# A change to a kernel

A Trainium2 kernel in raw Bass. Each change is traced through the code before it is run; then its result is given, and at the end why.

## The inputs

From the reference program:

~~~python
D_MODEL = 1024
BATCH = 1
SEQ = 1024
DEPTH = 1
DEC_BATCH = 1
DEC_SEQ = 64
PAST_LEN = 512
CHUNK = 64
D_LRU = 512
N_LRU_HEADS = 8
LRU_HEAD_DIM = D_LRU // N_LRU_HEADS
CONV_WIDTH = 4
LRU_C = 8.0
D_S5 = 512
S5_GROUP = 16
N_S5_GROUPS = D_S5 // S5_GROUP
S5_STATE = 64
D_MIX = D_LRU + D_S5
D_IN = 2 * D_LRU + D_S5
PEER_HEADS = 8
PEER_NKEYS = 128
PEER_EXPERTS = PEER_NKEYS * PEER_NKEYS
PEER_DQ = 256
PEER_TOPK = 16
PEER_BLOCK = 256
EPS = 1e-6
kernel_name = "hybrid_rglru_s5_peer_stream_step"
~~~

The reference program's inputs, by name, type and shape:

~~~text
x_prompt: float32 [1, 1024, 1024]
x_sample: float32 [1, 64, 1024]
cache_conv: float32 [1, 1, 3, 512]
state_lru: float32 [1, 1, 512]
state_s5_re: float32 [1, 1, 32, 64]
state_s5_im: float32 [1, 1, 32, 64]
c_prompt: float32 [1, 1024]
c_sample: float32 [1, 1024]
w_ada: float32 [1, 1024, 6144]
b_ada: float32 [1, 6144]
norm1: float32 [1, 1024]
norm2: float32 [1, 1024]
w_in: float32 [1, 1024, 1536]
conv_w: float32 [1, 4, 512]
conv_b: float32 [1, 512]
lru_wa: float32 [1, 8, 64, 64]
lru_ba: float32 [1, 512]
lru_wx: float32 [1, 8, 64, 64]
lru_bx: float32 [1, 512]
lru_lam: float32 [1, 512]
s5_a_re: float32 [1, 32, 64]
s5_a_im: float32 [1, 32, 64]
s5_log_dt: float32 [1, 32]
s5_b_re: float32 [1, 32, 64, 16]
s5_b_im: float32 [1, 32, 64, 16]
s5_c_re: float32 [1, 32, 16, 64]
s5_c_im: float32 [1, 32, 16, 64]
s5_d: float32 [1, 512]
s5_w_glu: float32 [1, 512, 512]
s5_b_glu: float32 [1, 512]
gn_lru: float32 [1, 512]
gn_s5: float32 [1, 512]
w_out: float32 [1, 1024, 1024]
peer_wq: float32 [1, 1024, 2048]
peer_keys: float32 [1, 8, 2, 128, 128]
peer_u: float32 [1, 16384, 1024]
peer_v: float32 [1, 16384, 1024]
norm_f: float32 [1024]
~~~

## The kernel

This version passes the check below. Parts that the changes do not touch are left out, as marked.

~~~python
from contextlib import ExitStack
import concourse.bass as bass
from concourse import mybir
F32 = mybir.dt.float32
F32R = mybir.dt.float32r
U32 = mybir.dt.uint32
ALU = mybir.AluOpType
ACT = mybir.ActivationFunctionType
AX = mybir.AxisListType
P = 128
DM = 1024
DK = DM // P
SEQ, DSEQ = 1024, 64
NT = SEQ + DSEQ
L = 8
NC, NCS = SEQ // L, DSEQ // L
DL = 512
ML = DL // P
DIN = 3 * DL
CW = 4
LRU_C = 8.0
G, GS, SP = 32, 16, 64
PAIRS = G // 2
HEADS, TOPK, NKEYS = 8, 16, 128
NTILE = 9
EPS = 1e-6
SLOTS = NC + 1 + NCS + 1
SFLAT = PAIRS * SLOTS
CHUNKS = [(0, 3, 384), (3, 3, 384), (6, 2, 320)]
NS = 4
NSC = NS * P
ND = NT - NSC
NB = ND // 64
DCHUNKS = [(0, 5, 320), (5, 4, 256)]
NROWS = P * P
STEPS = NS * P // 8
TWO_PI = 6.283185307179586
MAGIC = 12582912.0
NEG = -3.0e38
NLINK = 20
NCAND = 4 * 16 + 12 * 4
PACK = {}
_at = 0
for _n, _w in (("cT", 16), ("norm1", 8), ("norm2", 8), ("conv_w", 16), ("conv_b", 4), ("ba", 4), ("bx", 4),
               ("lam", 4), ("bglu", 4), ("gnl", 4), ("gns", 4), ("h0", 4), ("cache", 12), ("are", 16), ("aim", 16),
               ("ldt", 16), ("s0re", 16), ("s0im", 16), ("bre", 256), ("bim", 256), ("cre", 256), ("cim", 256),
               ("wa", 512), ("wx", 512)):
    PACK[_n] = (_at, _at + _w)
    _at += _w
NPACK = _at
ARENA = 49936
PRM = 49936
W1 = NC + 1 + NCS
NMOD = 32
X0, HT, WZ, WU = 0, 9216, 17920, 26112
WADA = (9216, 13312, 30208, 34304)
OC, K0, XR, TMP1152, JUNK0, BADA = 38400, 17920, 43008, 43008, 44160, 47360
BBW, PWW, PWR, DDG, TMP256 = 48112, 48624, 48912, 49168, 49680
EE, XRTMP, UT_, US_, U8_ = 0, 4416, 30464, 34848, 26112
VV, T1, T2, MD = (4416, 6624), 35360, 43008, 45216
XAP, XAS, XC, GA, TT = 26112, 8832, 0, 43760, 26112
RG, IG, TG, HS, YL = 9216, 13568, 17920, 0, 17920
WGLU, MODB = 22272, (35360, 4416, 6464)
MROW, MROW0, GYT, YS5, SQ = 38400, 17920, 26112, 34848, (9216, 13568)
WOUT, X1, MT, JUNK3 = (4416, 39200), 22272, 31488, 32512
G1B, G2B = 43760, 45808
XN2, H2T = 0, 9216
IALL, PICK, WQ, KEYS, QT, SB, WK = 17920, 21376, 27136, 31232, 33280, 35456, 37760
CAND, CW2, D1, D0 = 38016, 40320, 42624, 44928
TURN = (4608, 5632, 6656, 7680, 23296, 24320, 47232, 48256)
HHI, HLO, RING, UR, UH, YSP, GATE, UVI, HROW = 0, 4608, 9216, 17408, 19456, 21504, 25600, 26112, 27136
PQ, CB, ITR = 9216, 31232, 47616
YB, WR, CBD, VR = 31232, 35840, 40448, 42752
XL, NF, JUNK4, G2L = 0, 17408, 18432, 19456
def trunk(nc, A, O):
    with ExitStack() as ctx:
        def sb(name, shape, dt=F32):
            return ctx.enter_context(nc.sbuf_tensor(name, shape, dt))
        def sem(name):
            return ctx.enter_context(nc.semaphore(name))
        base = nc.sbuf_base
        base += -base % 32
        arena = sb("arena", [P, ARENA + NPACK])
        def placed(name, off, n):
            return nc.alloc_sbuf_tensor_at(name, [P, n], F32, offset=base + 4 * off)
        h2_buf, wq_buf = placed("h2", H2T, 8704), placed("wq", WQ, 4096)
        turn_buf = [placed(f"u_turn{b}", at, 1024) for b, at in enumerate(TURN)]
        u_in_buf, v_in_buf, c_in_buf = placed("u_raw", UR, 2048), placed("v_rows", VR, 8192), placed("c_raw", CBD, 2304)
        w_in_buf, y_sum_buf = placed("w", WR, 4608), placed("y_sum", YB, 4608)
        ring_buf, h_rows, y_rows = placed("ring", RING, 8192), placed("h_rows", HROW, 4096), placed("y_rows", YSP, 4096)
        gates = placed("gates", GATE, 512)
        x1_buf, norm_f_buf = placed("x1", XL, 9216), placed("norm_f", NF, 1024)
        square_buf, g2_buf = placed("square", JUNK4, 1024), placed("g2_row", G2L, 1024)
        def rounded(name, off, n):
            return nc.alloc_sbuf_tensor_at(name, [P, n], F32R, offset=base + 4 * off)
        h_hi, h_lo = rounded("h_hi", HHI, 4608), rounded("h_lo", HLO, 4608)
        u_hi, u_lo = rounded("u_hi", UH, 2048), rounded("u_lo", UR, 2048)
        prm = placed("prm", PRM, NPACK)
        ident = sb("ident", [P, P])
        ones = sb("ones", [P, 1])
        iota = sb("iota", [P, P])
        mcol = sb("mcol", [P, 48, 2])
        csil = sb("csil", [P, 16])
        a1 = sb("a1", [P, DK, 2])
        a2 = sb("a2", [P, DK, 2])
        s5c = sb("s5c", [P, 24, PAIRS])
        ssq = sb("ssq", [P, 4 * NTILE])
        lrc = sb("lrc", [P, 24])
        fin = sb("fin", [P, 72])
        rms3 = sb("rms3", [P, 30])
        rms4 = sb("rms4", [P, 30])
        ps = [ctx.enter_context(nc.psum_tensor(f"ps{i}", [P, 512], F32)) for i in range(8)]
        coef = nc.dram_tensor("coef_dram", (64, P, NB, 2, 64), F32, kind="Internal").ap()
        u_table = nc.dram_tensor("u_table", (NROWS, DM), F32, kind="Internal").ap()
        k0d = nc.dram_tensor("k0_dram", (GS, 4096), F32, kind="Internal").ap()
        yd = nc.dram_tensor("y_dram", (8, GS, 4, L, W1), F32, kind="Internal").ap()
        g2d = nc.dram_tensor("g2_dram", (P, DM), F32, kind="Internal").ap()
        x1d = nc.dram_tensor("x1_dram", (P, 9216), F32, kind="Internal").ap()
        def ar(off, n, parts=P):
            return arena[0:parts, off:off + n]
        def seg(buf, off, n, parts=P):
            return buf[0:parts, off:off + n]
        def par(name, parts=P):
            return prm[0:parts, PACK[name][0]:PACK[name][1]]
        ddg = ar(DDG, DL, GS)
# ... lines 126 to 130 left out
        at = PICK
# ... lines 132 to 141 left out
        def iall(a, n, t0, nt, h):
            v = ar(IALL + 1152 * a + P * t0, P * nt, n).rearrange("p (t j) -> p t j", t=nt)
            return v[:, :, bass.ds(TOPK * h, TOPK)]
        def itc(a, b, n, k):
            return ar(ITR + ND * a, ND)[:, bass.ds(64 * b + n, k)]
# ... lines 147 to 149 left out
        def slot(n):
            return seg(ring_buf, 1024 * n, 1024)
        S = {}
        def s(name):
            if name not in S:
                S[name] = sem(name)
            return S[name]
        plan, where = [], {}
        def jobs(stage, n, who):
            for i in range(n):
                where[stage, i] = len(plan)
                plan.append(who(i) if callable(who) else who)
# ... lines 162 to 185 left out
        def empties(upto, e):
            return sum(p == e for p in plan[:upto])
        def bank_for(pe, stage, i):
            j = where[stage, i]
            if j >= 8:
                pe.wait_ge(emptied[plan[j - 8]], empties(j - 7, plan[j - 8]))
            return ps[j % 8]
        def filled(eng, stage, i):
            j = where[stage, i]
            eng.wait_ge(bank_full, j + 1)
            return ps[j % 8]
        def stage_emptied(eng, stage, n=None):
            upto = where[stage, (n or n_stage[stage]) - 1] + 1
            for e in ("act", "dve"):
                if empties(upto, e):
                    eng.wait_ge(emptied[e], empties(upto, e))
        block = ctx.enter_context(nc.Block())
        def group(q, e):
            return 8 * (q // 2) + 2 * e + q % 2
        def y_groups(q):
            return [2 * n + q // 6 for n in range(3 * (q % 6), min(3 * (q % 6) + 3, PAIRS))]
        ut = ar(UT_, G * W1).rearrange("p (g n) -> p g n", g=G)
        def cols(t):
            return (t * P, P) if t < 8 else (SEQ, DSEQ)
# ... lines 210 to 225 left out
        def _(sp):
            def load(dst, src, name, n=16):
                sp.dma_start(dst, src).then_inc(s(name), n)
            load(prm[:, :], A["pack"], "params_in")
            load(ar(BADA, P, 48), A["b_ada"][0].rearrange("(j p) -> j p", p=P), "b_ada_in")
# ... lines 231 to 256 left out
            def load_mod(n):
                load(ar(MODB[n % 3], 2048).rearrange("p (k n) -> p k n", k=8),
                     wv[:, :, 2048 + 256 * n:2048 + 256 * n + 256], f"w_ada_in{n % 3}")
# ... lines 260 to 264 left out
            for j in range(L):
                load(tv[GS * j:GS * j + GS, :, GS * j:P], kv[:, :, 0:P - GS * j], "toeplitz_in")
            sp.wait_ge(bank_full, where["z", 23] + 1)
            load(ar(WGLU, 2048).rearrange("p (k n) -> p k n", k=4), A["w_glu"].rearrange("(k p) n -> p k n", p=P),
                 "w_glu_in")
            sp.wait_ge(bank_full, where["y", 11] + 1)
            sp.wait_ge(s("fin_ready"), 1)
            load_mod(1)
            load_mod(2)
            for n in range(3, NMOD // 2):
                if n % 2 == 0:
                    sp.wait_ge(bank_full, where["modB", (n - 3) // 2] + 1)
                else:
                    sp.wait_ge(s("mod_done"), (n - 3) // 2 + 1)
                load_mod(n)
            stage_emptied(sp, "y")
            sp.wait_ge(s("fin_ready"), 2)
            sp.dma_start(O["fin"], fin[:, :]).then_inc(s("states_out"), 16)
            stage_emptied(sp, "modT")
            for half in range(2):
                load(ar(WOUT[half], 4096).rearrange("p (k n) -> p k n", k=4),
                     A["w_out"][512 * half:512 * half + 512].rearrange("(k p) n -> p k n", p=P), "w_out_in")
            stage_emptied(sp, "g1")
            sp.dma_start(g2d, ar(G2B, 1024)).then_inc(s("g2_out"), 16)
            sp.wait_ge(s("ys5_ready"), ML)
            load(ar(X1, 8192).rearrange("p (k d) -> p k d", k=8), A["xp"], "x_again_in")
            load(ar(X1 + 8192, 1024, DSEQ), A["xs"], "x_again_in")
            sp.wait_ge(s("g2_out"), 16)
            sp.wait_ge(s("x1_ready"), NTILE)
            sp.dma_start(x1d[:, 0:8192], ar(X1, 8192)).then_inc(s("x1_out"), 16)
            sp.dma_start(x1d[0:DSEQ, 8192:9216], ar(X1 + 8192, 1024, DSEQ)).then_inc(s("x1_out"), 16)
            sp.wait_ge(s("x1_out"), 32)
            stage_emptied(sp, "h2T")
            load(ar(KEYS, 2048), A["keys"], "keys_in")
            for h in range(2):
                load(seg(wq_buf, 2048 * h, 2048), A["wq"][h], f"wq_in{h}")
            for r in range(5):
                load(turn_buf[r][:, :], A["ut"][r], f"ut_in{r}")
            def turn_table(i, first=False, last=False):
                for r in range(32):
                    b = r % 8
                    sp.wait_ge(s("ut_moved"), 64 * i + 2 * r + 2)
                    sp.dma_start(u_table[bass.ds(4096 * i + P * r, P), :], turn_buf[b][:, :]).then_inc(
                        s(f"table_out{b}"), 16)
                    if not (last and r >= 27):
                        b = (r + 5) % 8
                        if not (first and r < 3):
# ... lines 312 to 323 left out
            def store_block(b, buf):
                sp.wait_ge(s("c_moved"), 16 * b + 16)
                sp.dma_start(coef[:, :, bass.ds(b, 1), :, :].rearrange("g p b e n -> p g (b e n)"),
                             ar(CB + 8192 * buf, 8192).rearrange("p (g n) -> p g n", g=64)).then_inc(
                    s(f"coef_out{buf}"), 16)
# ... lines 329 to 339 left out
            def load_u(t, e):
                sp.wait_ge(s("s_bank_full"), 4 * t + 2 * e - 2)
                load(seg(u_in_buf, 1024 * e, 1024), A["ut"][bass.ds(2 * t + e, 1)].rearrange("t p n -> (t p) n"),
                     f"u_in{e}")
            def load_c(t, u):
                load(seg(c_in_buf, 1152 * u, 1152), coef[bass.ds(t, 1)].rearrange("t p b e n -> (t p) (b e n)"),
                     f"c_in{u}")
            def load_v(t, r):
                load(seg(v_in_buf, 2048 * r, 2048), A["vt"][bass.ds(t, 1)].rearrange("t p n -> (t p) n"), f"v_in{r}")
            def load_step(t, r, first=False):
                load_u(t, 0)
                sp.wait_ge(s("w_weighed"), 4 * t - 4)
                load_c(t, r % 2)
                load_u(t, 1)
                if not first:
                    sp.wait_ge(s("v_bank_full"), 8 * t - 8 * (r % 2) - 16)
                load_v(t, r)
# ... lines 357 to 381 left out
        def _(pool):
# ... lines 383 to 396 left out
                def lk(ins):
                    cnt[0] += 1
                    ins.then_inc(s("decode_chain"), 1)
                    pool.wait_ge(s("decode_chain"), 11 * h + cnt[0])
# ... lines 401 to 434 left out
            def u_rest_of(t, e):
                o = 1024 * e
                pool.wait_ge(s(f"u_hi_ready{e}"), t + 1)
                nc.gpsimd.tensor_tensor(u_lo[:, o:o + 1024], seg(u_in_buf, o, 1024),
                                        u_hi[:, o:o + 1024].bitcast(F32), ALU.subtract).then_inc(
                    s(f"u_lo_ready{e}"), 1)
            def u_rest(t):
                for e in range(2):
                    u_rest_of(t, e)
            pool.wait_ge(s("picksT_moved"), 6)
            u_rest(0)
            v_table = A["vt"].rearrange("t p (e d) -> (t p e) d", e=2)
            def gather(n, table, at):
                nc.gpsimd.indirect_dma_start(
                    out=slot(n), out_offset=None, in_=table,
                    in_offset=bass.IndirectOffsetOnAxis(ap=uvi[:, at:at + 1], axis=0)).then_inc(s(f"ring_in{n}"), 16)
            def u_row(g, p):
                if 8 * g + p >= 4:
                    pool.wait_ge(s("u_rows_done"), 8 * g + p - 3)
                gather(2 * (p % 4), u_table, 16 * g + p)
            def v_row(g, p):
                if 8 * g + p >= 4:
                    pool.wait_ge(s("v_rows_done"), 8 * g + p - 3)
                gather(2 * (p % 4) + 1, v_table, 16 * g + 8 + p)
# ... lines 459 to 469 left out
        def _(pe):
            mm = nc.tensor.matmul
            full = lambda ins: ins.then_inc(bank_full, 1)
            pe.wait_ge(s("csil_ready"), 1)
            cs = csil[:, :].rearrange("p (k s) -> p k s", s=2)
# ... lines 475 to 478 left out
            for n in range(4):
# ... lines 480 to 484 left out
                full(last)
            def rows_to_columns(stage, rows_of, at, n_cols):
                stage_emptied(pe, rows_of)
                b = bank_for(pe, stage, 0)
                for n in range(n_cols):
                    last = mm(b[:, 2 * n:2 * n + 2], ar(at + P * n, P, 2), ident[0:2, 0:2], start=True, stop=True)
                full(last)
            rows_to_columns("modA", "mod", MROW0, 16)
            def turn(stage, nd, src, srcs):
                for j in range(nd):
                    for q in range(3):
                        b = bank_for(pe, stage, 3 * j + q)
                        if q < 2:
                            for t in range(4):
                                last = nc.tensor.transpose(b[:, P * t:P * t + P], src(4 * q + t, j), ident[:, :])
                        else:
                            last = nc.tensor.transpose(b[:, 0:DSEQ], srcs(j), ident[0:DSEQ, 0:DSEQ])
                        full(last)
# ... lines 503 to 597 left out
            for q in range(6):
                b = bank_for(pe, "g1", q)
                for n in range(4):
                    j = (16 if q < 4 else 40) + 4 * (q % 2) + n
                    g = q // 2 % 2
                    last = mm(b[:, P * n:P * n + P], mcol[:, j, g:g + 1].to_broadcast([P, P]), ident[:, :],
                              start=True, stop=True)
                full(last)
            pe.wait_ge(s("gy_in"), 16 * 8)
            pe.wait_ge(s("w_glu_in"), 16)
            w = ar(WGLU, 2048).rearrange("p (k n) -> p k n", k=4)
            def token_sums(half):
                for t in range(NTILE):
                    c0, n = cols(t)
                    last = mm(ps[where["rms", 0] % 8][0:n, 9 * half + t:9 * half + t + 1], ar(SQ[half] + c0, n),
                              ones[:, :], start=True, stop=True)
                return last
            for m in range(ML):
                if m == ML - 1:
                    bank_for(pe, "rms", 0)
                    pe.wait_ge(s("sums_ready"), 1)
                    token_sums(0)
                for q, (k0, nk, width) in enumerate(CHUNKS):
                    b = bank_for(pe, "glu", 3 * m + q)
                    for k in range(4):
                        last = mm(b[:, 0:width], w[:, k, P * m:P * m + P], ar(GYT + NT * k + P * k0, width),
                                  start=k == 0, stop=k == 3)
                    full(last)
            pe.wait_ge(s("sums_ready"), 2)
            full(token_sums(1))
            pe.wait_ge(s("halves_scaled"), 2)
            pe.wait_ge(s("w_out_in"), 32)
            w = [ar(at, 4096).rearrange("p (k n) -> p k n", k=4) for at in WOUT]
            for t in range(NTILE):
                c0, n = cols(t)
                for nh in range(2):
                    for half, src in enumerate((YL, YS5)):
                        b = bank_for(pe, "mix", 4 * t + 2 * nh + half)
                        for k in range(4):
                            last = mm(b[0:n, :], ar(src + NT * k + c0, n), w[half][:, k, 512 * nh:512 * nh + 512],
                                      start=k == 0, stop=k == 3)
                        full(last)
            pe.wait_ge(s("xn2_ready"), NTILE)
            turn("h2T", 8, lambda t, j: ar(XN2 + 1024 * t + P * j, P), lambda j: ar(XN2 + 8192 + P * j, P, DSEQ))
            stage_emptied(pe, "h2T")
            h2 = seg(h2_buf, 0, 8704).rearrange("p (k n) -> p k n", k=8)
            pe.wait_ge(s("keys_in"), 16)
            def query(hd, hb, i, c, chunks, first=False):
                w = seg(wq_buf, 2048 * hb + 1024 * c, 1024).rearrange("p (k n) -> p k n", k=8)
                if c == 0 and 0 in chunks:
                    pe.wait_ge(s(f"wq_in{hb}"), 16 * i + 16)
                for q in chunks:
                    k0, nk, width = CHUNKS[q]
                    if not (first and c == 0):
                        pe.wait_ge(s("q_moved"), 3 * (2 * hd + c) + q - 2)
                    for k in range(8):
                        last = mm(ps[q][:, 0:width], w[:, k, :], h2[:, k, P * k0:P * k0 + width],
                                  start=k == 0, stop=k == 7)
                    last.then_inc(s("q_full"), 1)
            def key_scores(hd, c, first=False):
                if c == 0:
                    pe.wait_ge(s("kbuf_ready"), hd + 1)
                pe.wait_ge(s("q_moved"), 3 * (2 * hd + c) + 3)
                if not (first and c == 0):
                    pe.wait_ge(s("s_moved"), 2 * hd + c)
                for t in range(NTILE):
                    c0, n = cols(t)
                    last = mm(ps[3 + t // 4][0:n, P * (t % 4):P * (t % 4) + P], ar(QT + NT * c + c0, n),
                              kbuf[:, c, :], start=True, stop=True)
                last.then_inc(s("s_full"), 1)
            def turn_tiles(hd, rs, first=False):
                for r in rs:
                    pe.wait_ge(s(f"ut_in{r % 8}"), 32 * hd + 16 * (r // 8) + 16)
                    for half in range(2):
                        if not (first and r == 0):
                            pe.wait_ge(s("ut_moved"), 32 * hd + 2 * r + half - 1)
                        for k in range(4):
                            last = nc.tensor.transpose(ps[6 + half][:, P * k:P * k + P],
                                                       seg(turn_buf[r % 8], 512 * half + P * k, P), ident[:, :])
                        last.then_inc(s("ut_full"), 1)
# ... lines 678 to 719 left out
            def coef_block(b, first):
                for g in range(8):
                    pe.wait_ge(s("rows_ready"), 8 * b + g + 1)
                    if g % 2:
                        pe.wait_ge(s("i1_rows_ready"), 4 * b + g // 2 + 1)
                    if not (first and g < 4):
                        pe.wait_ge(s("c_moved"), 16 * b + 2 * g - 6)
                    for j in range(8):
                        bank = ps[2 * (g % 4) + j // 4][:, :].rearrange("p (i n) -> p n i", n=4)
                        last = mm(bank[:, j % 4, :], ar(PQ + 2048 * (g % 4) + P * j, P),
                                  ar(PQ + 2048 * (g % 4) + 1024 + P * j, P), start=True, stop=True)
                    last.then_inc(s("c_full"), 1)
# ... lines 732 to 753 left out
            def values(g, wp, m, first=False):
                d, (c0, nb, width) = m // 2, DCHUNKS[m % 2]
                if not (first and m < 4):
                    pe.wait_ge(s("y_added"), 16 * g + m - 3)
                for n in range(4):
                    r, e = 2 * wp + n // 2, n % 2
                    ow = 2304 * wp + 1152 * (n // 2) + ND * e + 64 * c0
                    last = mm(ps[4 + m % 4][:, 0:width], seg(v_in_buf, 2048 * r + 1024 * e + P * d, P),
                              seg(w_in_buf, ow, width), start=n == 0, stop=n == 3)
                last.then_inc(s("v_bank_full"), 1)
            def turn_step(k, r, first=False):
                wp, u = 1 - r // 2, r % 2
                g = 2 * k + (r // 2 - 1)
                for j in range(4):
                    scores(4 * k + r, j)
                    if u == 0 and j == 0:
                        for n in range(2):
                            pe.wait_ge(s(f"v_in{2 * wp + n}"), 16 * k + 16 * (r // 2))
                        pe.wait_ge(s("w_weighed"), 16 * k + 8 * (r // 2))
                    for m in (8 * u + 2 * j, 8 * u + 2 * j + 1):
                        values(g, wp, m, first)
# ... lines 775 to 799 left out
        def _(act):
            av = nc.scalar.activation
            done = lambda ins: ins.then_inc(emptied["act"], 1)
            act.wait_ge(s("params_in"), 32)
            av(csil[:, :], par("cT"), ACT.Sigmoid).then_inc(s("csig_ready"), 1)
            av(s5c[:, 0, :], par("ldt"), ACT.Exp).then_inc(s("s5_dt_ready"), 1)
            act.wait_ge(s("s5_lrdt_ready"), 1)
            av(s5c[:, 3, :], s5c[:, 1, :], ACT.Exp).then_inc(s("s5_mag_ready"), 1)
# ... lines 808 to 816 left out
            def mod_row(n):
                b = filled(act, "mod", n)
                done(nc.scalar.copy(ar(MROW0 + 512 * n, 512, 2), b[0:2, :]))
            mod_row(0)
            act.wait_ge(s("x_in"), 32)
            for t in range(NTILE):
                n = cols(t)[1]
                if t:
                    act.wait_ge(s("ssq1"), t)
                av(ar(JUNK0, 1024, n), ar(X0 + 1024 * t, 1024, n), ACT.Square, accum_out=ssq[0:n, t:t + 1]).then_inc(
                    s("ssq1"), 1)
            act.wait_ge(s("mean_squares_ready"), 2)
# ... lines 829 to 896 left out
                done(av(ut[:, gs[0]:gs[-1] + 1:2, :], b[:, 0:W1 * len(gs)].rearrange("p (g n) -> p g n", n=W1),
                        ACT.Gelu_apprx_tanh))
            act.wait_ge(emptied["act"], empties(where["y", 11] + 1, "act"))
            for k in range(L):
                act.dma_start(yd.rearrange("m i j k n -> i j m k n")[:, :, :, k],
                              ut[GS * k:GS * k + GS].rearrange("p (j m) n -> p j m n", m=8)).then_inc(s("y_stored"), 16)
            act.wait_ge(s("y_stored"), 16 * L)
            gy = ar(GYT, 4352).rearrange("p (j n) -> p j n", j=4)
            yv = yd.rearrange("m i j k n -> (m i) j k n")
            with nc.allow_non_contiguous_dma(reason="eight columns of each group"):
                for j in range(4):
                    act.dma_start(gy[:, j, 0:SEQ].rearrange("p (k c) -> p k c", k=L), yv[:, j, :, 0:P]).then_inc(
                        s("gy_in"), 16)
                    act.dma_start(gy[:, j, SEQ:NT].rearrange("p (k c) -> p k c", k=L), yv[:, j, :, P + 1:W1]).then_inc(
                        s("gy_in"), 16)
            for q in range(8):
                b = filled(act, "modB", q)
                done(nc.scalar.copy(ar(MROW + 512 * q, 512, 2), b[0:2, :]))
            act.wait_ge(s("yl_ready"), 1)
            for q in range(6):
                b = filled(act, "g1", q)
                done(nc.scalar.copy(ar(G1B + 512 * q if q < 4 else G2B + 512 * (q - 4), 512), b[:, :]))
            av(ar(SQ[0], 4352), ar(YL, 4352), ACT.Square).then_inc(s("sq_ready"), 1)
            def square_of_s5(m):
                act.wait_ge(s("ys5_ready"), m + 1)
                av(ar(SQ[1] + NT * m, NT), ar(YS5 + NT * m, NT), ACT.Square).then_inc(s("sq_ready"), 1)
            for m in range(ML):
                for q, (k0, nk, width) in enumerate(CHUNKS):
                    b = filled(act, "glu", 3 * m + q)
                    done(av(ar(YS5 + NT * m + P * k0, width), b[:, 0:width], ACT.Sigmoid, bias=par("bglu")[:, m:m + 1]))
                if m:
                    square_of_s5(m - 1)
            square_of_s5(ML - 1)
            act.wait_ge(s("mean_squares_ready"), 4)
            av(ssq[:, 0:16], ssq[:, 18:34], ACT.Sqrt).then_inc(s("roots_ready"), 1)
            av(ssq[0:DSEQ, 16:18], ssq[0:DSEQ, 34:36], ACT.Sqrt).then_inc(s("roots_ready"), 1)
            for t in range(NTILE):
                n = cols(t)[1]
                act.wait_ge(s("x1_ready"), t + 1)
                if t:
                    act.wait_ge(s("ssq3"), t)
                else:
                    act.wait_ge(s("ssq1"), NTILE)
                av(ar(JUNK3, 1024, n), ar(X1 + 1024 * t, 1024, n), ACT.Square, accum_out=rms3[0:n, t:t + 1]).then_inc(
                    s("ssq3"), 1)
            act.wait_ge(s("mean_squares_ready"), 6)
            av(rms3[:, 20:28], rms3[:, 10:18], ACT.Sqrt).then_inc(s("roots_ready"), 1)
            av(rms3[0:DSEQ, 28:29], rms3[0:DSEQ, 18:19], ACT.Sqrt).then_inc(s("roots_ready"), 1)
            act.wait_ge(s("a2_ready"), 1)
            modulated(act, "act", "h2T", h2_buf, a2, 24)
            act.wait_ge(s("keys_in"), 16)
            def softmax_exp(h):
                act.wait_ge(s("softmax_in"), h + 1)
                av(smx[:, 0:8, :], smx[:, 0:8, :], ACT.Exp)
                av(smx[0:DSEQ, 8, :], smx[0:DSEQ, 8, :], ACT.Exp).then_inc(s("softmax_exp"), 1)
            def table_moves(h, rs):
                for r in rs:
                    for half in range(2):
                        act.wait_ge(s("ut_full"), 32 * h + 2 * r + half + 1)
                        nc.scalar.copy(seg(turn_buf[r % 8], 512 * half, 512), ps[6 + half][:, :]).then_inc(
                            s("ut_moved"), 1)
# ... lines 958 to 961 left out
                def q_moves(c, qs):
                    for q in qs:
                        act.wait_ge(s("q_full"), 3 * (2 * h + c) + q + 1)
                        width = CHUNKS[q][2]
                        nc.scalar.copy(ar(QT + NT * c + 384 * q, width), ps[q][:, 0:width]).then_inc(s("q_moved"), 1)
                def s_moves(c):
                    act.wait_ge(s("s_full"), 2 * h + c + 1)
                    if not first:
                        act.wait_ge(s("scores_read"), 2 * h + c - 1)
                    for half in range(2):
                        nc.scalar.copy(ar(SB + 1152 * c + 512 * half, 512), ps[3 + half][:, :])
                    nc.scalar.copy(ar(SB + 1152 * c + 1024, P, DSEQ), ps[5][0:DSEQ, 0:P]).then_inc(s("s_moved"), 1)
# ... lines 974 to 1005 left out
            def u_first(t, e):
                act.wait_ge(s(f"u_in{e}"), 16 * t + 16)
                nc.scalar.copy(u_hi[:, 1024 * e:1024 * e + 1024], seg(u_in_buf, 1024 * e, 1024)).then_inc(
                    s(f"u_hi_ready{e}"), 1)
            def first_rows(b, g):
                at = PQ + 2048 * (g % 4)
                for j in range(8):
                    last = av(ar(at + P * j, P), iota[:, :], ACT.Square, scale=-1.0, bias=itc(0, b, 8 * g + j, 1))
                last.then_inc(s("i1_squares_ready"), 1)
                act.wait_ge(s("i1_squares_ready"), 4 * b + g // 2 + 1)
                rows = ar(at, 1024)
                av(rows, rows, ACT.Relu, scale=-1.0, bias=ones[:, :]).then_inc(s("i1_rows_ready"), 1)
# ... lines 1018 to 1064 left out
            def square_of(t):
                n = cols(t)[1]
                act.wait_ge(s("x2_done"), t + 1)
                if t:
                    act.wait_ge(s("ssq4"), t)
                else:
                    act.wait_ge(s("ssq3"), NTILE)
                av(seg(square_buf, 0, 1024, n), seg(x1_buf, 1024 * t, 1024, n), ACT.Square,
                   accum_out=rms4[0:n, t:t + 1]).then_inc(s("ssq4"), 1)
# ... lines 1074 to 1090 left out
        def _(dve):
            V = nc.vector
            chain = [0]
            def link(ins):
                chain[0] += 1
                ins.then_inc(s("dve_chain"), 1)
                dve.wait_ge(s("dve_chain"), chain[0])
            def tt(o, a, b, op):
                return V.tensor_tensor(o, a, b, op)
            def ts(o, a, x, y, op0, op1=None):
                return V.tensor_scalar(o, a, x, y, op0, op1) if op1 is not None else V.tensor_scalar(o, a, x, None, op0)
            done = lambda ins: ins.then_inc(emptied["dve"], 1)
            C = lambda i: s5c[:, i, :]
            dve.wait_ge(s("csig_ready"), 1)
            tt(csil[:, :], csil[:, :], par("cT"), ALU.mult).then_inc(s("csil_ready"), 1)
            dve.wait_ge(s("s5_dt_ready"), 1)
            tt(C(1), C(0), par("are"), ALU.mult).then_inc(s("s5_lrdt_ready"), 1)
            link(tt(C(2), C(0), par("aim"), ALU.mult))
            link(ts(lrc[:, 16:20], par("lam"), -1.0, None, ALU.mult))
            tt(lrc[:, 0:4], par("lam"), lrc[:, 16:20], ALU.max).then_inc(s("lam_abs_ready"), 1)
            dve.wait_ge(s("lam_exp_ready"), 1)
            ts(lrc[:, 8:12], lrc[:, 4:8], 1.0, None, ALU.add).then_inc(s("lam_w_ready"), 1)
            dve.wait_ge(s("lam_w_ready"), 1)
            link(ts(lrc[:, 20:24], lrc[:, 8:12], 1.0, None, ALU.is_equal))
# ... lines 1115 to 1123 left out
            link(ts(lrc[:, 20:24], lrc[:, 12:16], LRU_C / 2, None, ALU.mult))
            ts(lrc[:, 16:20], lrc[:, 12:16], -LRU_C, None, ALU.mult).then_inc(s("lam_ready"), 1)
            for f in range(2):
                ph, t = C(7 + 4 * f), C(5)
# ... lines 1128 to 1157 left out
            def b3(v, shape):
                return v.unsqueeze(2).to_broadcast(shape)
            def cmul(o_re, o_im, a_re, a_im, b_re, b_im, t1, neg=False, flag=None):
                tt(o_re, a_re, b_re, ALU.mult)
                link(tt(t1, a_im, b_im, ALU.mult))
# ... lines 1163 to 1188 left out
            for k in range(L):
                link(V.tensor_copy(pwr[:, :, :, k], pw[:, :, :, L - 1 - k]))
            def rnorm(src, mid, root, n8, ns, width, nth):
                ts(mid[:, 0:n8], src[:, 0:n8], 1.0 / width, EPS, ALU.mult, ALU.add).then_inc(s("mean_squares_ready"), 1)
                ts(mid[0:DSEQ, n8:n8 + ns], src[0:DSEQ, n8:n8 + ns], 1.0 / width, EPS, ALU.mult, ALU.add).then_inc(
                    s("mean_squares_ready"), 1)
                dve.wait_ge(s("roots_ready"), 2 * nth)
                link(V.reciprocal(root[:, 0:n8], root[:, 0:n8]))
                link(V.reciprocal(root[0:DSEQ, n8:n8 + ns], root[0:DSEQ, n8:n8 + ns]))
# ... lines 1198 to 1215 left out
            for t in range(NTILE):
                n = cols(t)[1]
                x = ar(X0 + 1024 * t, 1024, n)
                ts(x, x, ssq[0:n, 18 + t:19 + t], None, ALU.mult).then_inc(s("xn_ready"), 1)
            def mod_columns(stage, j0, nj):
                b = filled(dve, stage, 0)
                m = mcol[:, j0:j0 + nj, :]
                dve.wait_ge(emptied["dve"], empties(where[stage, 0], "dve"))
                done(tt(m, b[:, 0:2 * nj].rearrange("p (j s) -> p j s", s=2), m, ALU.add))
                dve.wait_ge(emptied["dve"], empties(where[stage, 0] + 1, "dve"))
            def one_plus(dst, sc0, norm, name):
                link(ts(dst[:, :, :], mcol[:, sc0:sc0 + 8, :], 1.0, None, ALU.add))
                tt(dst[:, :, :], dst[:, :, :], par(norm).unsqueeze(2).to_broadcast([P, 8, 2]), ALU.mult).then_inc(
                    s(name), 1)
            mod_columns("modA", 0, 16)
# ... lines 1231 to 1234 left out
            E = [ar(EE + SFLAT * r, SFLAT).rearrange("p (a n) -> p a n", a=PAIRS) for r in range(2)]
# ... lines 1236 to 1256 left out
            for m in range(ML):
                V.memset(ar(XAP + 1027 * m, 3), 0.0).then_inc(s("xa_clear"), 1)
                V.tensor_copy(ar(XAS + 67 * m, 3), par("cache")[:, 3 * m:3 * m + 3]).then_inc(s("xa_clear"), 1)
            stage_emptied(dve, "v")
            for r, name in enumerate(("s0re", "s0im")):
# ... lines 1262 to 1307 left out
            for m in range(ML):
# ... lines 1309 to 1311 left out
                                            op0=ALU.add, op1=ALU.mult))
                link(tt(ar(IG + o, NT), ar(IG + o, NT), ar(TG + o, NT), ALU.mult))
                V.tensor_tensor_scan(ar(HS + o, SEQ), ar(RG + o, SEQ), ar(IG + o, SEQ), 0.0, ALU.mult, ALU.add)
                link(V.tensor_tensor_scan(ar(HS + o + SEQ, DSEQ), ar(RG + o + SEQ, DSEQ), ar(IG + o + SEQ, DSEQ),
                                          par("h0")[:, m:m + 1], ALU.mult, ALU.add))
                V.tensor_copy(fin[:, 64 + m:65 + m], ar(HS + o + SEQ - 1, 1))
                last = V.tensor_copy(fin[:, 68 + m:69 + m], ar(HS + o + NT - 1, 1))
                if m == ML - 1:
                    last.then_inc(s("fin_ready"), 1)
                tk = lambda off, n: ar(off, n).rearrange("p (c k) -> p k c", k=L)
                ct = lambda off, n: ar(off, n).rearrange("p (k c) -> p k c", k=L)
                tt(ct(YL + o, SEQ), tk(HS + o, SEQ), tk(GA + o, SEQ), ALU.mult)
                last = tt(ct(YL + o + SEQ, DSEQ), tk(HS + o + SEQ, DSEQ), tk(GA + o + SEQ, DSEQ), ALU.mult)
            last.then_inc(s("yl_ready"), 1)
            dve.wait_ge(s("yl_ready"), 1)
            mod_columns("modT", 16, NMOD)
            one_plus(a2, 32, "norm2", "a2_ready")
            def summed(half, m):
                total = ar(SQ[half], NT)
                add = tt(total, total, ar(SQ[half] + NT * m, NT), ALU.add)
                if m < ML - 1:
                    link(add)
                else:
                    add.then_inc(s("sums_ready"), 1)
            def scaled(src, name, m):
                x = ar(src + NT * m, NT)
                return ts(x, x, par(name)[:, m:m + 1], None, ALU.mult)
            dve.wait_ge(s("sq_ready"), 1)
            for m in range(1, ML):
                summed(0, m)
            for m in range(ML):
                last = scaled(YL, "gnl", m)
            last.then_inc(s("halves_scaled"), 1)
            dve.wait_ge(s("gy_in"), 16 * 8)
            for m in range(ML + 1):
                if m < ML:
                    stage_emptied(dve, "glu", 3 * m + 3)
                    y = ar(YS5 + NT * m, NT)
                    tt(y, y, ar(GYT + NT * m, NT), ALU.mult).then_inc(s("ys5_ready"), 1)
                if m:
                    dve.wait_ge(s("sq_ready"), m + 1)
                    if m > 1:
                        summed(1, m - 1)
                    last = scaled(YS5, "gns", m - 1)
            last.then_inc(s("halves_scaled"), 1)
            b = filled(dve, "rms", 0)
            for half in range(2):
                V.tensor_copy(ssq[:, 8 * half:8 * half + 8], b[:, 9 * half:9 * half + 8])
                last = V.tensor_copy(ssq[0:DSEQ, 16 + half:17 + half], b[0:DSEQ, 9 * half + 8:9 * half + 9])
# ... lines 1361 to 1365 left out
            for t in range(NTILE):
                n, g = cols(t)[1], t // 8
                for nh in range(2):
                    m0, m1 = ar(MT + 512 * nh, 512, n), ar(X1 + 1024 * t + 512 * nh, 512, n)
                    rl = ssq[0:n, t:t + 1] if t < 8 else ssq[0:n, 16:17]
                    rs = ssq[0:n, 8 + t:9 + t] if t < 8 else ssq[0:n, 17:18]
                    b = filled(dve, "mix", 4 * t + 2 * nh)
                    done(ts(m0, b[0:n, :], rl, None, ALU.mult))
                    dve.wait_ge(emptied["dve"], empties(where["mix", 4 * t + 2 * nh] + 1, "dve"))
                    b = filled(dve, "mix", 4 * t + 2 * nh + 1)
                    done(V.scalar_tensor_tensor(out=m0, in0=b[0:n, :], scalar=rs, in1=m0, op0=ALU.mult, op1=ALU.add))
                    dve.wait_ge(emptied["dve"], empties(where["mix", 4 * t + 2 * nh + 1] + 1, "dve"))
                    link(tt(m0, m0, ar(G1B + 1024 * g + 512 * nh, 512, n), ALU.mult))
                    last = tt(m1, m1, m0, ALU.add)
# ... lines 1380 to 1384 left out
            for t in range(NTILE):
                n = cols(t)[1]
                ts(ar(XN2 + 1024 * t, 1024, n), ar(X1 + 1024 * t, 1024, n), rms3[0:n, 20 + t:21 + t], None,
                   ALU.mult).then_inc(s("xn2_ready"), 1)
            dve.wait_ge(s("a2_ready"), 1)
            modulated(dve, "dve", "h2T", h2_buf, a2, 24)
            stage_emptied(dve, "h2T")
# ... lines 1392 to 1394 left out
                def lk(ins):
                    cnt[0] += 1
                    ins.then_inc(s("pick_chain"), 1)
                    dve.wait_ge(s("pick_chain"), NLINK * h + cnt[0])
# ... lines 1399 to 1513 left out
            tt(h_lo[:, :].rearrange("p (k n) -> p k n", k=8),
               seg(h2_buf, 0, 8704).rearrange("p (k n) -> p k n", k=8)[:, :, NSC:NT],
               h_hi[:, :].rearrange("p (k n) -> p k n", k=8).bitcast(F32), ALU.subtract).then_inc(s("h_split"), 1)
            dve.wait_ge(s("h_split"), 2)
            dve.wait_ge(s("picksT_moved"), 6)
# ... lines 1519 to 1543 left out
            def dot(g, u, p):
                dve.wait_ge(s(f"ring_in{2 * (p % 4)}"), 32 * g + 16 * (p // 4) + 16)
                row = slot(2 * (p % 4))
                V.scalar_tensor_tensor(out=row, in0=row, scalar=1.0, in1=h_rows[:, bass.ds(1024 * tile_of[0], 1024)],
                                       op0=ALU.mult, op1=ALU.mult, accum_out=dots[:, u, p:p + 1]).then_inc(
                    s("u_rows_done"), 1)
            def weights_of(g, u):
                dve.wait_ge(s("acts_ready"), g + 1)
                tt(acts[:, u, :], acts[:, u, :], gates[:, bass.ds(8 * g, 8)], ALU.mult).then_inc(s("pick_weights"), 1)
                dve.wait_ge(s("pick_weights"), g + 1)
            def add_row(g, u, p, first=False):
                dve.wait_ge(s(f"ring_in{2 * (p % 4) + 1}"), 32 * g + 16 * (p // 4) + 16)
                if not (first and p == 0):
                    dve.wait_ge(s("v_rows_done"), 8 * g + p)
                y = y_rows[:, bass.ds(1024 * tile_of[1], 1024)]
                V.scalar_tensor_tensor(out=y, in0=slot(2 * (p % 4) + 1), scalar=acts[:, u, p:p + 1], in1=y,
                                       op0=ALU.mult, op1=ALU.add).then_inc(s("v_rows_done"), 1)
            def add_up(t, m, first=False):
                c0, nb, width = DCHUNKS[m % 2]
                dve.wait_ge(s("v_bank_full"), 16 * t + m + 1)
                if not first:
                    dve.wait_ge(s("y_added"), 16 * t + m - 15)
                y = seg(y_sum_buf, ND * (m // 2) + 64 * c0, width)
                tt(y, ps[4 + m % 4][:, 0:width], y, ALU.add).then_inc(s("y_added"), 1)
            def u_rest(t, e):
                o = 1024 * e
                dve.wait_ge(s(f"u_hi_ready{e}"), t + 1)
                tt(u_lo[:, o:o + 1024], seg(u_in_buf, o, 1024), u_hi[:, o:o + 1024].bitcast(F32),
                   ALU.subtract).then_inc(s(f"u_lo_ready{e}"), 1)
            def dve_step(k, r, first=False, early=False, last=False):
                t, u = 4 * k + r, r % 2
# ... lines 1575 to 1612 left out
            def sparse_sum(t):
                dve.wait_ge(s("v_rows_done"), P * (t + 1))
                y = seg(y_rows, 1024 * t, 1024)
                link(tt(y, y, g2_buf[:, :], ALU.mult))
                x = seg(x1_buf, 1024 * t, 1024)
                tt(x, y, x, ALU.add).then_inc(s("x2_done"), 1)
            def scaled_out(t):
                n = cols(t)[1]
                x = seg(x1_buf, 1024 * t, 1024, n)
                V.scalar_tensor_tensor(out=x, in0=x, scalar=rms4[0:n, 20 + t:21 + t], in1=seg(norm_f_buf, 0, 1024, n),
                                       op0=ALU.mult, op1=ALU.mult).then_inc(s("y_ready"), 1)
# ... lines 1624 to 1662 left out
_ROWS = {"pack": (P, NPACK), "b_ada": (2, 6 * DM), "ddiag": (GS, DL), "w_ada": (DM, 6 * DM), "xp": (P, L, DM),
         "xs": (DSEQ, DM), "w_in": (DM, DIN), "w_glu": (DL, DL), "w_out": (DM, DM), "keys": (P, 2048),
         "wq": (HEADS, P, 2048), "ut": (P, P, DM), "vt": (64, P, 2048), "norm_f": (P, DM)}
_OUTS = {"yp": (P, L, DM), "ys": (DSEQ, DM), "conv_p": (P, ML, 3), "conv_s": (P, ML, 3), "fin": (P, 72)}
def kernel(**inputs):
# ... lines 1668 to 1671 left out
    def chan(a):
        return a.reshape(a.shape[0], -1, P).transpose(2, 1, 0)
    def pairs(a):
        a = a.reshape((PAIRS, 2, SP) + a.shape[2:])
        return np.moveaxis(a, 0, 2).reshape((P, PAIRS) + a.shape[3:])
    def heads(a):
        out = np.zeros((P, ML, P), a.dtype)
        for h in range(8):
            o = 64 * (h % 2)
            out[o:o + 64, h // 2, o:o + 64] = a[h]
        return out
# ... lines 1683 to 1694 left out
    data = {
        "pack": np.concatenate([cols[n].reshape(P, -1) for n in PACK], axis=1),
        "b_ada": np.broadcast_to(v["b_ada"], (2, 6 * DM)),
        "ddiag": np.broadcast_to(v["s5_d"], (GS, DL)),
        "w_ada": v["w_ada"][0],
        "xp": v["x_prompt"][0].reshape(P, L, DM),
# ... lines 1701 to 1710 left out
    for name, shape in _ROWS.items():
        arrays[f"in_{name}"] = np.ascontiguousarray(data[name])
        assert arrays[f"in_{name}"].shape == shape, (name, arrays[f"in_{name}"].shape)
        A[name] = nc.dram_tensor(f"in_{name}", shape, F32, kind="ExternalInput").ap()
    for name, shape in _OUTS.items():
        O[name] = nc.dram_tensor(f"out_{name}", shape, F32, kind="ExternalOutput").ap()
# ... lines 1717 to 1722 left out
    def s5(o):
        return f[:, o:o + 16].reshape(2, SP, PAIRS).transpose(2, 0, 1).reshape(1, 1, G, SP)
# ... lines 1725 to 1728 left out
~~~

## The check

Each version is built for the chip and then run in the instruction-level simulator with its race detector on. The run must end, and the outputs must be finite and agree with the reference within bounds. A version can fail by a data race, a semaphore race, a deadlock, NaN or inf, wrong values, a read of memory that it has not written, or a refusal by the build. The simulator fills memory that was never written with NaN and refuses most reads of bytes that still belong to an earlier tile.

## Change 1, to the kernel above

~~~diff
--- before.py
+++ after.py
@@ -61,7 +61,8 @@
 XAP, XAS, XC, GA, TT = 26112, 8832, 0, 43760, 26112
 RG, IG, TG, HS, YL = 9216, 13568, 17920, 0, 17920
 WGLU, MODB = 22272, (35360, 4416, 6464)
-MROW, MROW0, GYT, YS5, SQ = 38400, 17920, 26112, 34848, (9216, 13568)
+MROW, MROW0, GYT, YS5, SQ = 38400, 17920, 26112, 34848, (30464, 13568)
+YLH, WOH = 9216, 0
 WOUT, X1, MT, JUNK3 = (4416, 39200), 22272, 31488, 32512
 G1B, G2B = 43760, 45808
 XN2, H2T = 0, 9216
@@ -95,6 +96,9 @@
             return nc.alloc_sbuf_tensor_at(name, [P, n], F32R, offset=base + 4 * off)
         h_hi, h_lo = rounded("h_hi", HHI, 4608), rounded("h_lo", HLO, 4608)
         u_hi, u_lo = rounded("u_hi", UH, 2048), rounded("u_lo", UR, 2048)
+        yl_hi, yl_lo = rounded("yl_hi", YLH, 4352), rounded("yl_lo", YL, 4352)
+        yl_buf, wo_buf = placed("yl", YL, 4352), placed("w_out0", WOUT[0], 4096)
+        wo_hi, wo_lo = rounded("wo_hi", WOH, 4096), rounded("wo_lo", WOUT[0], 4096)
         prm = placed("prm", PRM, NPACK)
         ident = sb("ident", [P, P])
         ones = sb("ones", [P, 1])
@@ -627,16 +631,25 @@
             full(token_sums(1))
             pe.wait_ge(s("halves_scaled"), 2)
             pe.wait_ge(s("w_out_in"), 32)
-            w = [ar(at, 4096).rearrange("p (k n) -> p k n", k=4) for at in WOUT]
+            pe.wait_ge(s("yl_split"), 2)
+            pe.wait_ge(s("wo_split"), 2)
+            w = ar(WOUT[1], 4096).rearrange("p (k n) -> p k n", k=4)
+            w_parts = [v[:, :].rearrange("p (k n) -> p k n", k=4) for v in (wo_hi, wo_lo)]
+            y_parts = [v[:, :].rearrange("p (k n) -> p k n", k=4) for v in (yl_hi, yl_lo)]
             for t in range(NTILE):
                 c0, n = cols(t)
                 for nh in range(2):
-                    for half, src in enumerate((YL, YS5)):
-                        b = bank_for(pe, "mix", 4 * t + 2 * nh + half)
-                        for k in range(4):
-                            last = mm(b[0:n, :], ar(src + NT * k + c0, n), w[half][:, k, 512 * nh:512 * nh + 512],
-                                      start=k == 0, stop=k == 3)
-                        full(last)
+                    e = slice(512 * nh, 512 * nh + 512)
+                    b = bank_for(pe, "mix", 4 * t + 2 * nh)
+                    for k in range(4):
+                        for i, (y, o) in enumerate(((0, 0), (0, 1), (1, 0))):
+                            last = mm(b[0:n, :], y_parts[y][:, k, c0:c0 + n], w_parts[o][:, k, e],
+                                      start=k == 0 and i == 0, stop=k == 3 and i == 2)
+                    full(last)
+                    b = bank_for(pe, "mix", 4 * t + 2 * nh + 1)
+                    for k in range(4):
+                        last = mm(b[0:n, :], ar(YS5 + NT * k + c0, n), w[:, k, e], start=k == 0, stop=k == 3)
+                    full(last)
             pe.wait_ge(s("xn2_ready"), NTILE)
             turn("h2T", 8, lambda t, j: ar(XN2 + 1024 * t + P * j, P), lambda j: ar(XN2 + 8192 + P * j, P, DSEQ))
             stage_emptied(pe, "h2T")
@@ -909,14 +922,14 @@
                         s("gy_in"), 16)
                     act.dma_start(gy[:, j, SEQ:NT].rearrange("p (k c) -> p k c", k=L), yv[:, j, :, P + 1:W1]).then_inc(
                         s("gy_in"), 16)
+            act.wait_ge(s("yl_ready"), 1)
+            av(ar(SQ[0], 4352), ar(YL, 4352), ACT.Square).then_inc(s("sq_ready"), 1)
             for q in range(8):
                 b = filled(act, "modB", q)
                 done(nc.scalar.copy(ar(MROW + 512 * q, 512, 2), b[0:2, :]))
-            act.wait_ge(s("yl_ready"), 1)
             for q in range(6):
                 b = filled(act, "g1", q)
                 done(nc.scalar.copy(ar(G1B + 512 * q if q < 4 else G2B + 512 * (q - 4), 512), b[:, :]))
-            av(ar(SQ[0], 4352), ar(YL, 4352), ACT.Square).then_inc(s("sq_ready"), 1)
             def square_of_s5(m):
                 act.wait_ge(s("ys5_ready"), m + 1)
                 av(ar(SQ[1] + NT * m, NT), ar(YS5 + NT * m, NT), ACT.Square).then_inc(s("sq_ready"), 1)
@@ -1324,8 +1337,6 @@
                 last = tt(ct(YL + o + SEQ, DSEQ), tk(HS + o + SEQ, DSEQ), tk(GA + o + SEQ, DSEQ), ALU.mult)
             last.then_inc(s("yl_ready"), 1)
             dve.wait_ge(s("yl_ready"), 1)
-            mod_columns("modT", 16, NMOD)
-            one_plus(a2, 32, "norm2", "a2_ready")
             def summed(half, m):
                 total = ar(SQ[half], NT)
                 add = tt(total, total, ar(SQ[half] + NT * m, NT), ALU.add)
@@ -1342,6 +1353,16 @@
             for m in range(ML):
                 last = scaled(YL, "gnl", m)
             last.then_inc(s("halves_scaled"), 1)
+            dve.wait_ge(s("halves_scaled"), 1)
+            V.tensor_copy(yl_hi[:, :], yl_buf[:, :]).then_inc(s("yl_split"), 1)
+            dve.wait_ge(s("yl_split"), 1)
+            tt(yl_lo[:, :], yl_buf[:, :], yl_hi[:, :].bitcast(F32), ALU.subtract).then_inc(s("yl_split"), 1)
+            mod_columns("modT", 16, NMOD)
+            one_plus(a2, 32, "norm2", "a2_ready")
+            dve.wait_ge(s("w_out_in"), 32)
+            V.tensor_copy(wo_hi[:, :], wo_buf[:, :]).then_inc(s("wo_split"), 1)
+            dve.wait_ge(s("wo_split"), 1)
+            tt(wo_lo[:, :], wo_buf[:, :], wo_hi[:, :].bitcast(F32), ALU.subtract).then_inc(s("wo_split"), 1)
             dve.wait_ge(s("gy_in"), 16 * 8)
             for m in range(ML + 1):
                 if m < ML:
~~~

### Trace

1. The diff, in order.
 - Constants: `SQ[0]` moves from 9216 to 30464. New `YLH` = 9216 and `WOH` = 0.
 - Allocation: F32R names `yl_hi`, `yl_lo`, `wo_hi`, `wo_lo`, and F32 names `yl_buf`, `wo_buf`, all placed over the arena.
 - PE mix: two new waits; the YL half becomes twelve F32R products per bank, and the YS5 half keeps four.
 - ACT: the `yl_ready` wait and the square into `SQ[0]` move before the modB copies.
 - DVE: `mod_columns("modT")` and `one_plus(a2)` move after the YL scaling; two splits with semaphores `yl_split` and `wo_split` are added.

2. Space of `SQ[0]`: 30464 to 34816.
 - `ut` occupies 32*137 = 4384 words, 30464 to 34848. Its printed readers are the eight `yd` stores, and ACT runs `act.wait_ge(s("y_stored"), 16 * L)` before the square. That closes it.
 - YS5 starts at 34848 and MODB[0] at 35360, so neither is touched.
 - GYT ends at 30464, which is exactly adjacent.

3. Does the x reload hit live sums? X1's last tile is 30464 to 31488 on 64 partitions, and the sum is 30464 to 31552.
 - SP waits `s("ys5_ready"), ML`. The fourth increment follows `stage_emptied(dve, "glu", 12)`, hence ACT's read of the last glu bank, hence PE's glu matmuls 9 to 11.
 - `token_sums(0)` is issued before those, at `m == ML - 1`. The Trainium skill's tensor engine page says matmuls start and complete in program order.
 - DVE's `summed(0, m)` is earlier still. MT at 31488 and JUNK3 at 32512 are written only after mix results. No race.

4. Space of the new halves.
 - `yl_hi`, 9216 to 13568, lies over RG. RG's last scan is inside a `link(...)` on DVE, and the copy follows on the same engine.
 - `wo_hi`, 0 to 4096, lies over HS, whose last readers feed `yl_ready`, which DVE waits for.
 - `wo_lo` takes WOUT[0], 4416 to 8512, and `yl_lo` takes YL, 17920 to 22272, both in place.
 - XN2 (0 to 9216) is written after all mix banks have been read, through x1, ssq3 and the roots. H2T at 9216 follows the h2T transposes, which PE issues after mix. Both are ordered.

5. Does the moved ACT wait close a cycle?
 - ACT now stops for `yl_ready` with modB banks still full. DVE reaches `yl_ready` after its scans. Lines 1262 to 1307 are partly left out; the printed ACT text between the y outputs and modB contains only the DMAs, so no ACT product for the scans is displaced.
 - ACT then squares, incrementing `sq_ready` to 1, and copies the eight modB banks. DVE takes `sq_ready` 1, sums, scales, splits YL, and only then waits for the modT bank. PE can fill it after ACT's copies.
 - The modT emptying lets SP load both halves of w_out; `w_out_in` reaches 32, and DVE splits wo. SP issues these loads before its wait on g1. ACT's g1 copies depend on modT, not on the wo split.
 - No cycle is visible.

6. Counts.
 - `yl_split`: 1 by the copy, 2 by the subtraction, and PE waits 2. `wo_split` is the same.
 - `halves_scaled` is 1 after the fourth YL scale; PE waits 2, which the YS5 scale supplies. DVE's new wait of 1 can be met only by DVE's own first increment.
 - `w_out_in` gains a waiter, not an increment, and 32 means both loads have landed.
 - `dve_chain` is counted in trace order, and the moved `one_plus` is traced in its new place.
 - modT keeps its index in the plan, so the `emptied` counts do not alter.

7. PE mix flags. For bank index 4t + 2nh, the first product is k = 0, i = 0 with `start`, and the last is k = 3, i = 2 with `stop`, twelve in all.
 - At t = 0 the stationary slice is 128 columns; at t = 4 it starts at 512; at t = 8 it is 1024 to 1088, 64 columns into `b[0:64, :]`. The width of 512 fp32 fills one bank.
 - Both operands of each product are F32R. hi·hi + hi·lo + lo·hi omits only lo·lo, so the arithmetic is sound.
 - One `full(last)` per bank keeps the count.

8. In-place subtraction. `tt(yl_lo, yl_buf, yl_hi.bitcast(F32))` reads and writes the same words at the same index. `u_lo` has the same form over `u_in_buf`. Its inputs are separated from the preceding copy by `dve.wait_ge(s("yl_split"), 1)`, which the Trainium skill's vector page requires for a same-engine read after write.

9. Who writes the bytes that `yl_buf` reads?
 - `yl_buf` is a tensor of its own, made by `placed("yl", YL, 4352)`. Its only uses are `yl_buf[:, :]` as a source in the copy and in the subtraction. No line writes it.
 - The bytes come from `tt(ct(YL + o, SEQ), ...)` and `scaled(YL, "gnl", m)`, both through `ar`, that is, under `arena`.
 - `wo_buf` is the same: the load is `load(ar(WOUT[half], 4096)...)`, under `arena`, and the read is `wo_buf[:, :]`.

10. Does the rest of the kernel ever read a placed name whose bytes came under another?
 - `wq_buf` is loaded as `seg(wq_buf, ...)`, `turn_buf[r]` as `turn_buf[r][:, :]`, and `u_in_buf`, `c_in_buf` and `v_in_buf` through their own names. `h2_buf` is passed by name into `modulated(..., h2_buf, a2, 24)`, and its readers use `h2_buf`.
 - `u_lo` is written as `u_lo`, though it overlays `u_in_buf`. `prm` is loaded as `prm` although it lies inside the arena's span.
 - In the printed lines each placed tensor with a visible writer is filled under its own name. The new reads are the first that are not.

11. Does that matter to the check? The simulator refuses most reads of bytes that still belong to an earlier tile. When the first `V.tensor_copy(yl_hi[:, :], yl_buf[:, :])` runs, all 4352 words per partition were last written as `arena`, and `yl` has received nothing. If ownership follows the tensor that wrote, this read is refused on every schedule, before the wo split is reached. If ownership follows raw addresses, the read sees finished data.

12. Weighing. Ordering, counts, flags and overlap all closed in steps 2 to 8. One fault remains, and it does not depend on timing: `yl_buf` and then `wo_buf` read bytes written only under `arena`. The forecast is a refused read at the YL split, as memory that belongs to another tensor. The remaining doubt is whether aliases at one address are treated as one memory; in that case the version would pass, with the x reload over the new `SQ[0]` as its riskiest access, closed by the `ys5_ready` wait.

Verdict before the run: it reads memory that it has not written, or goes out of bounds (chance of passing: 37 in 100).

### Result

The version read memory that it had not written, or went out of bounds.

~~~text
RuntimeError: Attempt to read data for sbuf tensor yl_78 (id: 36) accessed memory that's potentially conflicting with
  - arena (line 79, 
~~~

## Trying a fix

Steps 9 to 11 found this fault. The message, cut after "line 79,", names `yl_78` as the tensor read and `arena` as the conflicting owner: `yl_buf` reads bytes written through `ar`. `wo_buf` repeats the slip. Reading both sources through `ar` mends it, leaving their writers alone.

~~~diff
--- before.py
+++ after.py
@@ -98,5 +98,4 @@
         u_hi, u_lo = rounded("u_hi", UH, 2048), rounded("u_lo", UR, 2048)
         yl_hi, yl_lo = rounded("yl_hi", YLH, 4352), rounded("yl_lo", YL, 4352)
-        yl_buf, wo_buf = placed("yl", YL, 4352), placed("w_out0", WOUT[0], 4096)
         wo_hi, wo_lo = rounded("wo_hi", WOH, 4096), rounded("wo_lo", WOUT[0], 4096)
         prm = placed("prm", PRM, NPACK)
@@ -1355,13 +1354,13 @@
             last.then_inc(s("halves_scaled"), 1)
             dve.wait_ge(s("halves_scaled"), 1)
-            V.tensor_copy(yl_hi[:, :], yl_buf[:, :]).then_inc(s("yl_split"), 1)
+            V.tensor_copy(yl_hi[:, :], ar(YL, 4352)).then_inc(s("yl_split"), 1)
             dve.wait_ge(s("yl_split"), 1)
-            tt(yl_lo[:, :], yl_buf[:, :], yl_hi[:, :].bitcast(F32), ALU.subtract).then_inc(s("yl_split"), 1)
+            tt(yl_lo[:, :], ar(YL, 4352), yl_hi[:, :].bitcast(F32), ALU.subtract).then_inc(s("yl_split"), 1)
             mod_columns("modT", 16, NMOD)
             one_plus(a2, 32, "norm2", "a2_ready")
             dve.wait_ge(s("w_out_in"), 32)
-            V.tensor_copy(wo_hi[:, :], wo_buf[:, :]).then_inc(s("wo_split"), 1)
+            V.tensor_copy(wo_hi[:, :], ar(WOUT[0], 4096)).then_inc(s("wo_split"), 1)
             dve.wait_ge(s("wo_split"), 1)
-            tt(wo_lo[:, :], wo_buf[:, :], wo_hi[:, :].bitcast(F32), ALU.subtract).then_inc(s("wo_split"), 1)
+            tt(wo_lo[:, :], ar(WOUT[0], 4096), wo_hi[:, :].bitcast(F32), ALU.subtract).then_inc(s("wo_split"), 1)
             dve.wait_ge(s("gy_in"), 16 * 8)
             for m in range(ML + 1):
~~~

Both splits now read under `arena`, the name that wrote the bytes, and each rounded half is written and read by PE under its own name. Offsets, sizes and counts stay as they were. The remaining risk is a fault behind the refused read: a left-out line that later reads the bytes of `yl_lo` or `wo_hi` as `arena` without rewriting them, or a wait in the left-out parts. The printed order supports a pass. Chance of passing: 80 in 100.

The patched version was refused by the build.

~~~text
DOES NOT COMPILE: (TensorTensor: I-12680)Source Kernel "kernel:"File "kernel.py",line 1111 [INTERNAL_ERROR] [NCC_IBIR228] State buffer allocation failed: total size of tensors that need to be allocated in state buffer to execute I-12680 exceeds state buffer per-partition capacity.
Total accessed bytes per partition: 243448
Tensor details:
arena: 208624 Bytes per Partition and total of: 26703872 Bytes in SB
yl_hi_76: 17408 Bytes per Partition and total of: 2228224 Bytes in SB
yl_lo_77: 17408 Bytes per Partition and total of: 2228224 Bytes in SB
SB partition size: 229376
[cut]
~~~

### A second try, on top of the first

The first fault's cause stands; the first patch fell short. At line 1111 the build refuses a TensorTensor touching `arena`, `yl_hi_76` and `yl_lo_77`: it charges each tensor in full despite the overlay. 208624 + 17408 + 17408 is 243440; the message gives 243448, above 229376. Reading `ar(YL, 4352)` in the subtraction brought `arena` in. The wo subtraction repeats this: 208624 + 2 * 16384 = 241392. One repair is subtractions without `arena`, with sources written under placed names. The YL products can write `yl_buf` (226032 with `arena`), and the square can read it. The scale must use it for input and output, since `arena`, `yl` and `prm` (8880) make 234912. `w_out` half 0 can load into `wo_buf`. Changing the writers adds no instruction or semaphore.

~~~diff
--- before.py
+++ after.py
@@ -98,4 +98,5 @@
         u_hi, u_lo = rounded("u_hi", UH, 2048), rounded("u_lo", UR, 2048)
         yl_hi, yl_lo = rounded("yl_hi", YLH, 4352), rounded("yl_lo", YL, 4352)
+        yl_buf, wo_buf = placed("yl", YL, 4352), placed("w_out0", WOUT[0], 4096)
         wo_hi, wo_lo = rounded("wo_hi", WOH, 4096), rounded("wo_lo", WOUT[0], 4096)
         prm = placed("prm", PRM, NPACK)
@@ -286,5 +287,6 @@
             stage_emptied(sp, "modT")
             for half in range(2):
-                load(ar(WOUT[half], 4096).rearrange("p (k n) -> p k n", k=4),
+                w_dst = ar(WOUT[1], 4096) if half else wo_buf[:, :]
+                load(w_dst.rearrange("p (k n) -> p k n", k=4),
                      A["w_out"][512 * half:512 * half + 512].rearrange("(k p) n -> p k n", p=P), "w_out_in")
             stage_emptied(sp, "g1")
@@ -923,5 +925,5 @@
                         s("gy_in"), 16)
             act.wait_ge(s("yl_ready"), 1)
-            av(ar(SQ[0], 4352), ar(YL, 4352), ACT.Square).then_inc(s("sq_ready"), 1)
+            av(ar(SQ[0], 4352), yl_buf[:, :], ACT.Square).then_inc(s("sq_ready"), 1)
             for q in range(8):
                 b = filled(act, "modB", q)
@@ -1332,7 +1334,7 @@
                     last.then_inc(s("fin_ready"), 1)
                 tk = lambda off, n: ar(off, n).rearrange("p (c k) -> p k c", k=L)
-                ct = lambda off, n: ar(off, n).rearrange("p (k c) -> p k c", k=L)
-                tt(ct(YL + o, SEQ), tk(HS + o, SEQ), tk(GA + o, SEQ), ALU.mult)
-                last = tt(ct(YL + o + SEQ, DSEQ), tk(HS + o + SEQ, DSEQ), tk(GA + o + SEQ, DSEQ), ALU.mult)
+                ct = lambda off, n: seg(yl_buf, off, n).rearrange("p (k c) -> p k c", k=L)
+                tt(ct(o, SEQ), tk(HS + o, SEQ), tk(GA + o, SEQ), ALU.mult)
+                last = tt(ct(o + SEQ, DSEQ), tk(HS + o + SEQ, DSEQ), tk(GA + o + SEQ, DSEQ), ALU.mult)
             last.then_inc(s("yl_ready"), 1)
             dve.wait_ge(s("yl_ready"), 1)
@@ -1351,16 +1353,17 @@
                 summed(0, m)
             for m in range(ML):
-                last = scaled(YL, "gnl", m)
+                x = seg(yl_buf, NT * m, NT)
+                last = ts(x, x, par("gnl")[:, m:m + 1], None, ALU.mult)
             last.then_inc(s("halves_scaled"), 1)
             dve.wait_ge(s("halves_scaled"), 1)
-            V.tensor_copy(yl_hi[:, :], ar(YL, 4352)).then_inc(s("yl_split"), 1)
+            V.tensor_copy(yl_hi[:, :], yl_buf[:, :]).then_inc(s("yl_split"), 1)
             dve.wait_ge(s("yl_split"), 1)
-            tt(yl_lo[:, :], ar(YL, 4352), yl_hi[:, :].bitcast(F32), ALU.subtract).then_inc(s("yl_split"), 1)
+            tt(yl_lo[:, :], yl_buf[:, :], yl_hi[:, :].bitcast(F32), ALU.subtract).then_inc(s("yl_split"), 1)
             mod_columns("modT", 16, NMOD)
             one_plus(a2, 32, "norm2", "a2_ready")
             dve.wait_ge(s("w_out_in"), 32)
-            V.tensor_copy(wo_hi[:, :], ar(WOUT[0], 4096)).then_inc(s("wo_split"), 1)
+            V.tensor_copy(wo_hi[:, :], wo_buf[:, :]).then_inc(s("wo_split"), 1)
             dve.wait_ge(s("wo_split"), 1)
-            tt(wo_lo[:, :], ar(WOUT[0], 4096), wo_hi[:, :].bitcast(F32), ALU.subtract).then_inc(s("wo_split"), 1)
+            tt(wo_lo[:, :], wo_buf[:, :], wo_hi[:, :].bitcast(F32), ALU.subtract).then_inc(s("wo_split"), 1)
             dve.wait_ge(s("gy_in"), 16 * 8)
             for m in range(ML + 1):
~~~

Both subtractions now touch only placed tensors, 52224 and 49152 bytes per partition, and each source is written under the name that is read. The products and the square stay at 226032, below 229376. Addresses, order and counts are unchanged. The remaining risks are a left-out line that reads the YL bytes as `arena` or uses `ct`, and a race or a wrong value that the refused build hid; nothing printed shows either. Chance of passing: 82 in 100.

The patched version passed the check.

The run confirms that the writers' names satisfy the simulator and the build; the patched version was not run on a chip. It only quiets the check: the same bytes are read after the same waits, and nothing of the change is given up.

"The scale must use it" is more than was shown. "Reading both sources through `ar` mends it" is false: the build refused that patch. The edits were not tested singly.

## Why change 1 failed

The rule comes from the check, which "refuses most reads of bytes that still belong to an earlier tile", and from its message: ownership follows the tensor that wrote, not the address. Before the change PE read these bytes as `ar(src + NT * k + c0, n)`, the name that wrote them.

The first patch met a second rule, of the build: overlaid tensors that one instruction accesses can each be charged in full, even where their addresses coincide.

By the code only the tools object: the names mean the same bytes, and the waits stand between write and read. No chip run shows it.

The trace in hindsight. The forecast was right. Steps 9 and 11 decided it, and both hold. The message settles step 12's doubt whether aliases at one address count as one memory; they do not. The patched version also bears out the moved ACT square, the new place of `SQ[0]` and the semaphore counts in the simulator. The trace did not ask what the build charges for overlaid tensors in one instruction, which the first try ran into.

Step 5 is false in "Lines 1262 to 1307 are partly left out": that range is left out whole. The ACT text it cites is printed in full, so that no ACT product for the scans is displaced holds; what DVE waits for before the scans is unseen, so the finding of no cycle rests partly on unseen code. Step 10 also leans on left-out text, such as `modulated`, and limits itself to printed writers. Step 12's second read, `wo_buf`, is mended in the patched version by loading through `wo_buf[:, :]`; as its own refusal it was not run.

To carry over. When a change adds a named tensor over bytes that another tensor already covers and reads through it, check that the last write before that read went through the same name; in this simulator, equal addresses and correct waits are not enough. Then add up the full sizes of the tensors that each instruction touches, because the build may charge an overlay twice.
